# A change to a kernel

A Trainium2 kernel in Tile for eight cores. Each change is traced through the code before it is run; then its result is given, and at the end why.

## The inputs

From the reference program:

~~~python
D_MODEL = 2048
BATCH = 1
SEQ = 256
DEPTH = 1
HEAD_DIM = 128
N_HEADS_A = D_MODEL // (2 * HEAD_DIM)
N_KV_A = 2
N_HEADS_B = D_MODEL // (2 * HEAD_DIM)
N_KV_B = 2
N_HEADS = N_HEADS_A + N_HEADS_B
MIX_WIDTH = N_HEADS * HEAD_DIM
IDX_HEADS = 16
IDX_DIM = 64
TOPK_MAX = 256
WINDOW = 128
Q_BLOCK = 128
D_FF = 11 * D_MODEL // 4
CONV_WIDTH = 3
N_MOD = 6
EPS = 1e-6
NEG = -1e30
IN_WIDTH = (N_HEADS_A * HEAD_DIM + 2 * N_KV_A * HEAD_DIM + IDX_HEADS * IDX_DIM + IDX_DIM + IDX_HEADS
            + N_HEADS_B * HEAD_DIM + 2 * N_KV_B * HEAD_DIM)
kernel_name = "hymba_dsa_swa_sink_alibi_convffn_adaln"
_drawn_inputs = setup_float32
def setup_float32(seed: int = 0) -> dict:
    key = jax.random.key(0)
    ks = jax.random.split(key, 16)
    f32 = jnp.float32
    D = D_MODEL
    nrm = lambda k, shape, s: jax.random.normal(k, shape, f32) * s
    return {
        "x": nrm(ks[0], (BATCH, SEQ, D), 1.0),
        "c": nrm(ks[1], (BATCH, D), 1.0),
        "w_ada": nrm(ks[2], (DEPTH, D, N_MOD * D), 0.5 * D ** -0.5),
        "b_ada": nrm(ks[3], (DEPTH, N_MOD * D), 0.02),
        "g_mix": 1.0 + nrm(ks[4], (DEPTH, D), 0.02),
        "w_in": nrm(ks[5], (DEPTH, D, IN_WIDTH), D ** -0.5),
        "sinks": nrm(ks[6], (DEPTH, N_HEADS_B), 1.0),
        "w_o": nrm(ks[7], (DEPTH, MIX_WIDTH, D), MIX_WIDTH ** -0.5),
        "g_ffn": 1.0 + nrm(ks[8], (DEPTH, D), 0.02),
        "w_gate": nrm(ks[9], (DEPTH, D, D_FF), D ** -0.5),
        "w_up": nrm(ks[10], (DEPTH, D, D_FF), D ** -0.5),
        "conv_w": nrm(ks[11], (DEPTH, CONV_WIDTH, D_FF), CONV_WIDTH ** -0.5),
        "conv_b": nrm(ks[12], (DEPTH, D_FF), 0.02),
        "w_down": nrm(ks[13], (DEPTH, D_FF, D), D_FF ** -0.5),
        "g_final": 1.0 + nrm(ks[14], (D,), 0.02),
    }
def setup_float32(seed=0):
    import zlib
    import numpy as np
    out = dict(_drawn_inputs(seed))
    spreads = {}
    factors = {'g_mix': 3.582, 'sinks': 8.372, 'g_ffn': 8.0, 'conv_b': 23.875, 'g_final': 7.625}
    for name, (base, spread) in spreads.items():
        noise = np.random.default_rng([zlib.crc32(name.encode()), seed]).standard_normal(out[name].shape)
        drawn = base * np.exp(spread * noise) if base else spread * noise
        out[name] = __import__('jax').numpy.asarray(drawn.astype(out[name].dtype))
    for name, factor in factors.items():
        out[name] = (out[name] * factor).astype(out[name].dtype)
    return out
def setup_inputs():
    return {k: jnp.asarray(v).astype(jnp.bfloat16) for k, v in setup_float32(0).items()}
~~~

## The kernel

This version passes the check below.

~~~python
import ml_dtypes
import numpy as np
from concourse import mybir
import concourse.bass as bass
BF = mybir.dt.bfloat16
F32 = mybir.dt.float32
ALU = mybir.AluOpType
ACT = mybir.ActivationFunctionType
AX = mybir.AxisListType
ET = mybir.EngineType
CO = ("core_a", "core_b", "hbm")
GROUPS = [list(range(8))]
D = 2048
NEG = -1e30
EPS = 1e-6
PICKED = -3e38
QS = 128.0 ** -0.5
def input_shard_spec():
    return {
        "x": (None, CO, None),
        "w_gate": (None, None, CO),
        "w_up": (None, None, CO),
        "w_o": (None, None, CO),
    }
def _tables():
    bf = ml_dtypes.bfloat16
    slopes = (2.0 ** (-8.0 * np.arange(1, 17, dtype=np.float32) / 16)).astype(np.float32)
    sl = [slopes[0::2], slopes[1::2]]
    p = np.arange(128)
    ca = np.zeros((128, 160), np.float32)
    ca[:, :128] = np.eye(128)
    ca[p, 128 + p % 32] = 1.0
    cb = np.zeros((46, 512), np.float32)
    def parts(s):
        for row in range(3):
            part = s.astype(bf).astype(np.float32)
            yield row, part
            s = s - part
    for br in range(2):
        for g in range(2):
            o = (br * 2 + g) * 128
            cb[p % 32, o + p] = 1.0
            s = sl[br][g * 4 + p // 32]
            for row, part in parts(s):
                cb[40 + row, o + p] = part
            for row, part in parts(s * (p % 32)):
                cb[43 + row, o + p] = part
            cb[32 + g * 4 + p // 32, o + p] = 1.0
    per = np.zeros((8, 38, 2, 258), np.float32)
    j = np.arange(256)
    for r in range(8):
        t = 32 * r + np.arange(32)
        dist = t[:, None] - j[None, :]
        per[r, :32, 0, :256] = np.where(dist >= 0, 0.0, NEG)
        per[r, :32, 1, :256] = np.where((dist >= 0) & (dist < 128), 0.0, NEG)
        per[r, 32:35, :, :256] = j
        per[r, 32:35, 1, 256] = 32 * r
        per[r, 35:38, 1, 256] = 1.0
    par = np.zeros((8, 64, 2), np.float32)
    for r in range(8):
        par[r, :, r % 2] = 1.0
    return ca.astype(bf), cb.astype(bf), per.reshape(8, 38, 516).astype(bf), par
def kernel(tc, ins, outs):
    with tc.manual_schedule(engines={ET.PE, ET.Activation, ET.DVE, ET.SP}):
        _body(tc, ins, outs)
def _body(tc, ins, outs):
    nc = tc.nc
    out = outs[0][0]
    ca_np, cb_np, per_np, par_np = _tables()
    ca_d = nc.inline_tensor(ca_np, name="tabca")
    cb_d = nc.inline_tensor(cb_np, name="tabcb")
    per_d = nc.inline_tensor(per_np, name="tabcore")
    par_d = nc.inline_tensor(par_np, name="tabpar")
    apid = nc.scalar.partition_id()
    vpid = nc.vector.partition_id()
    gpid = nc.gpsimd.partition_id()
    AG = ("repeat", "R p f -> S p R f")
    A2A = ("rearrange", "R p S f -> S p R f")
    def opened(n, shared):
        return tc.collective(replica_groups=GROUPS, shared_outs=shared, sems=n)
    def send(cc, sem, o, i, kind):
        inc = cc.remote_dma_broadcast_einops(o, i, remote_sem=sem, **{kind[0]: kind[1]})
        return inc, cc.last_trigger
    def after(inst, deps):
        for d in deps:
            tc.add_manual_dep(inst.ins, d.ins.name, mybir.DependencyInfo(mybir.DependencyClass.Sync, mybir.DependencyReason.DATA), reason="load order")
    def ld(o, i, deps=()):
        inst = nc.sync.dma_start(out=o, in_=i)
        after(inst, deps)
        return inst
    with (
        tc.sbuf_pool(name="w", bufs=1) as wp,
        tc.sbuf_pool(name="sb", bufs=1) as sb,
        tc.psum_pool(name="ps", bufs=8) as pp,
    ):
        def ps(dt=F32):
            n = 512 if dt == F32 else 1024
            return pp.tile([128, n], dt, name="ps", tag="ps")
        def pre_table(func):
            nc.scalar.activation(out=junk[:], in_=one[:], func=func)
        def warm(n, src=None):
            p = ps()
            for _ in range(n):
                nc.tensor.matmul(p[:, 0:512], lhsT=ca[:, 0:128], rhs=wkv[:, 0:4, :] if src is None else src, start=True, stop=True)
        one = sb.tile([128, 1], F32, name="one")
        nc.vector.memset(one[:], 1.0)
        epst = sb.tile([128, 1], F32, name="epst")
        nc.vector.memset(epst[:], EPS)
        junk = sb.tile([128, 1], F32, name="junk")
        moda = sb.tile([128, 8, 3], F32, name="moda")
        shia = sb.tile([128, 8, 2], F32, name="shia")
        xTt = sb.tile([128, 16, 292], BF, name="xTt", tag="h", bufs=3)
        xTa = xTt[:].rearrange("p k c -> p (k c)")[:, 0:4096].rearrange("p (r k t) -> p r k t", r=8, k=16)
        xTav = xTa.rearrange("p r k t -> p r (k t)")
        qia = sb.tile([128, 8, 2, 32], BF, name="qia")
        qiav = qia[:].rearrange("p s h t -> p s (h t)")
        kxa = sb.tile([128, 8, 2, 32], BF, name="kxa")
        kxav = kxa[:].rearrange("p r e t -> p r (e t)")
        kva = sb.tile([128, 8, 256], BF, name="kva")
        qa = sb.tile([128, 8, 2, 32], BF, name="qa")
        qav = qa[:].rearrange("p s h t -> p s (h t)")
        oall = [sb.tile([128, 8, 256], BF, name=f"oa{br}") for br in range(2)]
        ya = [sb.tile([128, 8, 258], BF, name=f"ya{j}", tag="y4", bufs=2) for j in range(2)]
        sa = sb.tile([128, 8, 2], F32, name="sa")
        kr = sb.tile([80, 8, 33], F32, name="kr")
        col1 = opened(13, [moda[:], shia[:], xTav, kr[:], qiav, kxav, kva[:], qav, oall[0][:], oall[1][:], ya[0][:], ya[1][:], sa[:]])
        cc1 = col1.__enter__()
        free = list(cc1.sems)
        def post(o, i, kind):
            sem = free.pop(0)
            inc, trig = send(cc1, sem, o, i, kind)
            return sem, inc, o
        def arrive(*posts):
            for sem, inc, o in posts:
                cc1.wait_inc(sem, inc, acquire=[o])
        ca = sb.tile([128, 160], BF, name="ca")
        ld(ca[:], ca_d[:, :])
        cin = sb.tile([128, 16], BF, name="cin")
        ld(cin[:], ins["c"][0].rearrange("(p k) -> p k", k=16))
        x32t = wp.tile([128, 16, 256], BF, name="x32", tag="wa", bufs=4)
        x32 = x32t[0:32].rearrange("p k c -> p (k c)")[:, 0:2048]
        ld(x32, ins["x"][0])
        pid = nc.sync.partition_id()
        pre_table(ACT.Exp)
        rows = sb.tile([14, 128], BF, name="rows")
        nc.scalar.dma_start(
            out=rows[0:12, :],
            in_=ins["b_ada"][0].rearrange("(m r j p) -> m r j p", m=6, r=8, j=2)[:, bass.ds(apid, 1), :, :],
        )
        nc.scalar.dma_start(out=rows[12:14, :], in_=ins["g_mix"][0][bass.ds(apid * 256, 256)].rearrange("(j p) -> j p", j=2))
        wada = ins["w_ada"][0].rearrange("(p k) (m n) -> p k m n", k=16, m=6)
        wa = {}
        def load_ada(m, deps=(), hs=(0, 1)):
            if 0 in hs:
                wa[m] = wp.tile([128, 16, 256], BF, name=f"wa{m}", tag="wa", bufs=4)
            for h in hs:
                ld(wa[m][:, h * 8:h * 8 + 8, :], wada[:, h * 8:h * 8 + 8, m, bass.ds(pid * 256, 256)], deps if h == hs[0] else ())
        load_ada(1)
        win = ins["w_in"][0].rearrange("(k p) n -> p k n", p=128)
        wkr = wp.tile([128, 2, 80], BF, name="wkr")
        ld(wkr[:], win[:, bass.ds(pid * 2, 2), 2560:2640])
        load_ada(0)
        wqi = wp.tile([128, 16, 128], BF, name="wqi", tag="wqi")
        def load_qi(k0, k1, deps=()):
            ld(wqi[:, k0:k1, :], win[:, k0:k1, bass.ds(pid * 128 + 1536, 128)], deps)
        load_qi(0, 8)
        per = sb.tile([46, 2, 258], BF, name="per")
        nc.vector.memset(per[32:46], 0.0)
        onesf = sb.tile([128, 128], F32, name="onesf")
        nc.vector.memset(onesf[:], 1.0)
        onesb = sb.tile([128, 128], BF, name="onesb")
        nc.vector.memset(onesb[:], 1.0)
        ones = onesb[:, 0:1]
        ident = ca[:, 0:128]
        px0 = ps(BF)
        for k in range(16):
            nc.tensor.transpose(px0[:, k * 32:k * 32 + 32], x32[:, k * 128:k * 128 + 128], ident[0:32, 0:32])
        xs = sb.tile([128, 16, 32], BF, name="xs")
        nc.vector.tensor_copy(xs[:].rearrange("p k t -> p (k t)"), px0[:, 0:512])
        ce = sb.tile([128, 16], F32, name="ce")
        nc.scalar.activation(out=ce[:], in_=cin[:], func=ACT.Exp, scale=-1.0)
        nc.vector.tensor_scalar(out=ce[:], in0=ce[:], scalar1=1.0, scalar2=None, op0=ALU.add)
        nc.vector.reciprocal(out=ce[:], in_=ce[:])
        nc.vector.tensor_tensor(out=ce[:], in0=cin[:], in1=ce[:], op=ALU.mult)
        sc = sb.tile([128, 16, 2], BF, name="sc")
        nc.vector.tensor_copy(sc[:, :, 0], ce[:])
        nc.vector.tensor_tensor(out=sc[:, :, 1], in0=ce[:], in1=sc[:, :, 0], op=ALU.subtract)
        pre_table(ACT.Sqrt)
        vec = sb.tile([128, 18], F32, name="vec")
        identf = sb.tile([128, 128], F32, name="identf")
        self32 = sb.tile([128, 32], F32, name="self32")
        def ada_mm(m, hs=(0, 1), p=None):
            p = ps() if p is None else p
            for h in hs:
                for j in range(2):
                    for k in range(h * 8, h * 8 + 8):
                        nc.tensor.matmul(p[:, 2 * j:2 * j + 2], lhsT=wa[m][:, k, j * 128:j * 128 + 128], rhs=sc[:, k, :],
                                         start=(h + j + k == 0), stop=(k == 15), skip_group_check=True)
            return p
        def ada_out(p, m, dst, gain=None):
            q = sb.tile([128, 2, 2], F32, name="adq", bufs=2)
            nc.vector.tensor_copy(q[:].rearrange("p j c -> p (j c)"), p[:, 0:4])
            nc.vector.tensor_tensor(out=q[:, :, 0], in0=q[:, :, 0], in1=q[:, :, 1], op=ALU.add)
            last = nc.vector.tensor_tensor(out=(dst if gain is None else q[:, :, 1]), in0=q[:, :, 0], in1=vec[:, 2 * m:2 * m + 2], op=ALU.add)
            if gain is not None:
                last = nc.vector.scalar_tensor_tensor(out=dst, in0=q[:, :, 1], scalar=1.0, in1=vec[:, gain:gain + 2], op0=ALU.add, op1=ALU.mult)
            return last
        def ada(m, dst, gain=None):
            return ada_out(ada_mm(m), m, dst, gain)
        mod2 = sb.tile([128, 2], F32, name="mod2")
        WW = sb.tile([128, 16, 292], BF, name="WW", tag="h", bufs=3)
        mod = sb.tile([128, 3], F32, name="mod")
        nc.vector.memset(mod[:, 2:3], 0.0)
        nc.scalar.activation(out=WW[0:32].rearrange("p k c -> p (k c)")[:, 0:2048], in_=x32, func=ACT.Square, accum_out=mod[0:32, 2:3])
        p1 = ada_mm(1)
        pv = ps(BF)
        nc.tensor.transpose(pv[:, 0:14], rows[:], ident[0:14, 0:14])
        nc.vector.tensor_copy(vec[:, 0:14], pv[:, 0:14])
        lastm = ada_out(p1, 1, mod[:, 0:2], gain=12)
        pmod = post(moda[:], mod[:], AG)
        px = post(xTav, xs[:].rearrange("p k t -> p (k t)"), AG)
        nc.vector.tensor_copy(identf[:], ident)
        nc.vector.tensor_copy(self32[:], ca[:, 128:160])
        load_qi(8, 12, [lastm])
        load_qi(12, 16)
        wkv = wp.tile([128, 16, 128], BF, name="wkv")
        def load_kv(h, deps=()):
            ld(wkv[:, h * 8:h * 8 + 8, :], win[:, h * 8:h * 8 + 8, bass.ds(pid * 128 + (pid // 4) * 2128 + 1024, 128)], deps)
        load_kv(0)
        perv = per_d[:, :, :].rearrange("r p (b j) -> r p b j", b=2)[bass.ds(pid, 1)].rearrange("r p b j -> (r p) b j")
        ld(per[0:32], perv[0:32])
        ld(per[40:46], perv[32:38])
        ld(per[32:40, 1, 256:257], ins["sinks"][0].rearrange("(h o) -> h o", o=1))
        gfr = sb.tile([128, 256], BF, name="gfr")
        ld(gfr[:], ins["g_final"][bass.ds(pid * 256, 256)].partition_broadcast(128))
        par = sb.tile([64, 2], F32, name="par")
        ld(par[:], par_d[:, :, :][bass.ds(pid, 1)].rearrange("r p c -> (r p) c"))
        cb = sb.tile([46, 512], BF, name="cb")
        ld(cb[:], cb_d[:, :])
        wks = sb.tile([128, 2, 2, 80], BF, name="wks")
        for j in range(2):
            nc.scalar.activation(out=wks[:, 0, j, :], in_=wkr[:, j, :], func=ACT.Copy, scale=mod[:, j:j + 1])
            nc.vector.scalar_tensor_tensor(out=wks[:, 1, j, :], in0=wkr[:, j, :], scalar=mod[:, j:j + 1], in1=wks[:, 0, j, :], op0=ALU.mult, op1=ALU.subtract)
        p0 = ada_mm(0)
        lastm0 = ada_out(p0, 0, mod2[:])
        psh = post(shia[:], mod2[:], AG)
        sho = sb.tile([128, 2, 2], BF, name="sho")
        nc.vector.tensor_copy(sho[:, :, 0], mod2[:])
        nc.vector.tensor_tensor(out=sho[:, :, 1], in0=mod2[:], in1=sho[:, :, 0], op=ALU.subtract)
        warm(8, wa[1][:, 0:2, :])
        arrive(pmod)
        acol = moda[:, :, 0:2]
        def asc(k):
            return moda[:, k // 2, k % 2:k % 2 + 1]
        Wh, Wl = WW[:, :, 0:128], WW[:, :, 128:256]
        def whi(k):
            nc.scalar.activation(out=Wh[:, k, :], in_=wqi[:, k, :], func=ACT.Copy, scale=asc(k))
        def wlo(k):
            nc.vector.scalar_tensor_tensor(out=Wl[:, k, :], in0=wqi[:, k, :], scalar=asc(k), in1=Wh[:, k, :], op0=ALU.mult, op1=ALU.subtract)
        hT = sb.tile([128, 16, 292], BF, name="hT", tag="h", bufs=3)
        ALL = slice(0, 257)
        def hk(k, eng):
            o = hT[:, k, 0:256].rearrange("p (r t) -> p r t", r=8)
            if eng is nc.scalar:
                nc.scalar.activation(out=o, in_=xTa[:, :, k, :], func=ACT.Copy, scale=asc(k))
            else:
                eng.tensor_scalar(out=o, in0=xTa[:, :, k, :], scalar1=asc(k), scalar2=None, op0=ALU.mult)
        pqi = ps()
        def mqi(k):
            for e, part in enumerate((Wh, Wl)):
                nc.tensor.matmul(pqi[:, 0:256], lhsT=part[:, k, :], rhs=xTa[:, :, k, :], start=(k == 0 and e == 0), stop=(k == 15 and e == 1))
        rs8 = sb.tile([32, 8], F32, name="rs8")
        nc.scalar.activation(out=rs8[:], in_=moda[0:32, :, 2:3].rearrange("p r o -> p (r o)"), func=ACT.Sqrt, scale=1.0 / D, bias=epst[0:32, :])
        nc.vector.reciprocal(out=rs8[:], in_=rs8[:])
        dss = sb.tile([32, 8, 32], F32, name="dss", tag="dss")
        nc.vector.tensor_tensor(out=dss[:], in0=self32[0:32].unsqueeze(1).broadcast_to([32, 8, 32]), in1=rs8[:].unsqueeze(2).broadcast_to([32, 8, 32]), op=ALU.mult)
        rstd_b = sb.tile([128, 256], F32, name="rstd_b")
        for k in range(8):
            whi(k)
            wlo(k)
        arrive(px)
        for k in (7, 8):
            hk(k, nc.gpsimd)
        for k in (0, 1, 2):
            hk(k, nc.scalar)
        xTo = sb.tile([128, 2, 8, 1, 32], BF, name="xTo")
        for j in range(2):
            nc.vector.tensor_copy(xTo[:, j], xTa[:, :, bass.ds(vpid * 2 + j, 1), :])
        for k in (3, 4, 5, 6):
            hk(k, nc.vector)
        for k in range(4):
            mqi(k)
        pki = ps()
        for j in range(2):
            for e in range(2):
                nc.tensor.matmul(pki[0:80, 0:256], lhsT=wks[:, e, j, :], rhs=xTo[:, j].rearrange("p r o t -> p (r o t)"), start=(j + e == 0), stop=(j + e == 2), skip_group_check=True)
        for j in range(2):
            nc.tensor.matmul(pki[0:80, 256:258], lhsT=wkr[:, j, :], rhs=sho[:, j, :], start=False, stop=(j == 1), skip_group_check=True)
        pss = ps()
        nc.tensor.matmul(pss[:, 0:256], lhsT=onesf[0:32, :], rhs=dss[:].rearrange("p r t -> p (r t)"), start=True, stop=True)
        for k in range(4, 8):
            mqi(k)
        for k in range(8, 10):
            whi(k)
            wlo(k)
        pks = sb.tile([80, 8, 33], F32, name="pks")
        nc.scalar.copy(out=pks[:, :, 1:33], in_=pki[0:80, 0:256].rearrange("p (s t) -> p s t", s=8))
        nc.scalar.copy(out=rstd_b[:], in_=pss[:, 0:256])
        lastpk = nc.vector.tensor_reduce(out=pks[:, :, 0], in_=pki[0:80, 256:258].unsqueeze(1).broadcast_to([80, 8, 2]), axis=AX.X, op=ALU.add)
        pkr = post(kr[:], pks[:], A2A)
        load_kv(1, [lastpk])
        wq = wp.tile([128, 16, 256], BF, name="wq", tag="wq")
        def load_q(h, deps=()):
            ld(wq[:, h * 8:h * 8 + 8, :], win[:, h * 8:h * 8 + 8, bass.ds(pid * 256 + (pid // 4) * 1616, 256)], deps)
        load_q(0)
        load_q(1)
        for k in (9, 10, 11, 12, 13):
            hk(k, nc.gpsimd)
        arrive(psh)
        shc = sb.tile([128, 16, 2], BF, name="shc")
        shf = shia[:].rearrange("p r j -> p (r j)")
        nc.vector.tensor_copy(shc[:, :, 0], shf)
        nc.vector.tensor_tensor(out=shc[:, :, 1], in0=shf, in1=shc[:, :, 0], op=ALU.subtract)
        nc.vector.tensor_copy(hT[:, :, 256], shf)
        pb = ps()
        def mpb(ks):
            for k in ks:
                nc.tensor.matmul(pb[:, 0:2], lhsT=wqi[:, k, :], rhs=shc[:, k, :], start=(k == 0), stop=(k == 15))
        mqi(8)
        mqi(9)
        mpb(range(12))
        for k in range(10, 16):
            whi(k)
            wlo(k)
            mqi(k)
            if k == 12:
                mpb(range(12, 16))
        for k in (14, 15):
            hk(k, nc.scalar)
        qi = sb.tile([128, 256], F32, name="prj", bufs=3)
        c = sb.tile([128, 1], F32, name="bw", bufs=4)
        arrive(pkr)
        kc = sb.tile([80, 33], F32, name="kc")
        nc.vector.tensor_reduce(out=c[:], in_=pb[:, 0:2], axis=AX.X, op=ALU.add)
        nc.vector.tensor_reduce(out=kc[:], in_=kr[:].rearrange("p r c -> p c r"), axis=AX.X, op=ALU.add)
        nc.vector.tensor_tensor(out=kc[:, 1:33], in0=kc[:, 1:33], in1=rstd_b[0:80, bass.ds(vpid * 32, 32)], op=ALU.mult)
        nc.vector.tensor_tensor(out=qi[:], in0=pqi[:, 0:256], in1=rstd_b[:], op=ALU.mult)
        qis = sb.tile([128, 8, 2, 32], BF, name="qis")
        q3 = qi[:].rearrange("p (s t) -> p s t", s=8)
        half = [slice(0, 64), slice(64, 128)]
        kx = sb.tile([128, 2, 32], BF, name="kx")
        for h in range(2):
            nc.scalar.activation(out=kx[half[h], 0, :], in_=kc[0:64, 1:33], func=ACT.Identity, bias=kc[0:64, 0:1])
        nc.scalar.activation(out=qis[half[0], :, 0, :], in_=q3[half[0]], func=ACT.Identity, bias=c[half[0], :])
        pre_table(ACT.Exp)
        nc.vector.tensor_scalar(out=qis[half[1], :, 1, :], in0=q3[half[1]], scalar1=c[half[1], :], scalar2=None, op0=ALU.add)
        for h in range(2):
            nc.vector.scalar_tensor_tensor(out=kx[half[h], 1, :], in0=kc[0:64, 1:33], scalar=kc[0:64, 0:1], in1=kx[half[h], 0, :], op0=ALU.add, op1=ALU.subtract)
        pkx = post(kxav, kx[:].rearrange("p e t -> p (e t)"), AG)
        for h in (1, 0):
            hp, lp = half[h], half[1 - h]
            lastq = nc.vector.scalar_tensor_tensor(out=qis[lp, :, h, :], in0=q3[hp], scalar=c[hp, :], in1=qis[hp, :, h, :], op0=ALU.add, op1=ALU.subtract)
        pqia = post(qiav, qis[:].rearrange("p s h t -> p s (h t)"), A2A)
        rowsb = sb.tile([4, 128], BF, name="rowsb")
        ld(rowsb[0:2, :], ins["g_ffn"][0].rearrange("(r j p) -> r j p", r=8, j=2)[bass.ds(pid, 1)].rearrange("r j p -> (r j) p"))
        ld(rowsb[2:4, :], ins["g_final"].rearrange("(r j p) -> r j p", r=8, j=2)[bass.ds(pid, 1)].rearrange("r j p -> (r j) p"))
        cvr = sb.tile([4, 704], BF, name="cvr")
        ld(cvr[0:3, :], ins["conv_w"][0][:, bass.ds(pid * 704, 704)])
        ld(cvr[3:4, :], ins["conv_b"][:, bass.ds(pid * 704, 704)])
        wgu = wp.tile([128, 16, 1408], BF, name="wgu")
        wgv = ins["w_gate"][0].rearrange("(k p) n -> p k n", p=128)
        wuv = ins["w_up"][0].rearrange("(k p) n -> p k n", p=128)
        def load_gu(lo, hi, src, slo, deps=(), hs=(0, 1), n=8):
            for h in hs:
                ld(wgu[:, h * n:h * n + n, lo:hi], src[:, h * n:h * n + n, slo:slo + hi - lo], deps if h == hs[0] else ())
        wown = sb.tile([80, 2, 32], BF, name="wown")
        wsrc = kc[64:80, 1:33]
        nc.vector.tensor_scalar(out=wown[64:80, 0, :], in0=wsrc, scalar1=kc[64:80, 0:1], scalar2=None, op0=ALU.add)
        nc.vector.scalar_tensor_tensor(out=wown[64:80, 1, :], in0=wsrc, scalar=kc[64:80, 0:1], in1=wown[64:80, 0, :], op0=ALU.add, op1=ALU.subtract)
        pkv = ps()
        def kvmm(ks):
            for k in ks:
                nc.tensor.matmul(pkv[:, 0:257], lhsT=wkv[:, k, :], rhs=hT[:, k, ALL], start=(k == 0), stop=(k == 15))
        pqh = [ps(), ps()]
        def qmm(h, ks):
            for k in ks:
                nc.tensor.matmul(pqh[h][:, 0:257], lhsT=wq[:, k, h * 128:h * 128 + 128], rhs=hT[:, k, ALL], start=(k == 0), stop=(k == 15))
        kvmm(range(16))
        pw = ps()
        for e in range(2):
            nc.tensor.matmul(pw[0:32, 0:16], lhsT=wown[64:80, e, :], rhs=ca[64:80, 64:80], start=(e == 0), stop=(e == 1))
        def finq(p, scale=QS):
            raw = sb.tile([128, 258], F32, name="gs", bufs=2)
            nc.scalar.activation(out=raw[:, 0:257], in_=p[:, 0:257], func=ACT.Copy, scale=scale)
            nc.gpsimd.tensor_tensor(out=raw[:, 0:256], in0=raw[:, 0:256], in1=rstd_b[:], op=ALU.mult)
            return raw[:, 256:257], raw[:, 0:256]
        kvs = sb.tile([128, 256], BF, name="kvs")
        fc, fv = finq(pkv, 1.0)
        qmm(0, range(6))
        arrive(pkx, pqia)
        wsel = sb.tile([128, 4], F32, name="wsel")
        for h in range(4):
            nc.vector.tensor_copy(wsel[h * 32:h * 32 + 32, :], pw[0:32, 0:16].rearrange("p (c h) -> p c h", h=4)[:, :, h])
        selw = sb.tile([128, 2, 32], F32, name="selw")
        for c4 in range(2):
            nc.vector.tensor_scalar(out=selw[:, c4, :], in0=self32[:], scalar1=wsel[:, 2 + c4:3 + c4], scalar2=None, op0=ALU.mult)
        psc = ps()
        nc.tensor.matmul(psc[0:32, 0:256], lhsT=ca[0:32, 0:32], rhs=per[0:32, 0, 0:256], start=True, stop=False)
        sps = []
        for c4 in range(4):
            p = ps()
            qv = qia[:, 2 * c4:2 * c4 + 2, :, :]
            for e in range(2):
                nc.tensor.matmul(p[:, 0:256], lhsT=qv, rhs=kxa[:, :, e, :], start=(e == 0), stop=(e == 1))
            sps.append(p)
        rw = [sb.tile([128, 256], F32, name="rw", bufs=4) for _ in range(4)]
        nc.vector.tensor_scalar(out=rw[0][:], in0=sps[0][:, 0:256], scalar1=0.0, scalar2=wsel[:, 0:1], op0=ALU.max, op1=ALU.mult)
        for c4 in (1, 2, 3):
            nc.scalar.activation(out=rw[c4][:], in_=sps[c4][:, 0:256], func=ACT.Relu)
        lastkv = nc.scalar.activation(out=kvs[:], in_=fv, func=ACT.Identity, bias=fc)
        pkva = post(kva[:], kvs[:], AG)
        load_ada(2, [lastq])
        wo = wp.tile([128, 16, 256], BF, name="wo", tag="wo")
        wov = ins["w_o"][0].rearrange("(k p) n -> p k n", p=128)
        ld(wo[:, 8:16, :], wov[:, 8:16, :])
        load_ada(4, [lastkv], (0,))
        load_ada(4, (), (1,))
        nc.vector.scalar_tensor_tensor(out=rw[0][:], in0=rw[1][:], scalar=wsel[:, 1:2], in1=rw[0][:], op0=ALU.mult, op1=ALU.add)
        qmm(0, range(6, 11))
        nc.tensor.matmul(psc[0:32, 0:256], lhsT=selw[:, 0, :], rhs=rw[2][:], start=False, stop=False)
        nc.tensor.matmul(psc[0:32, 0:256], lhsT=self32[:], rhs=rw[0][:], start=False, stop=False)
        nc.tensor.matmul(psc[0:32, 0:256], lhsT=selw[:, 1, :], rhs=rw[3][:], start=False, stop=True)
        qmm(0, range(11, 16))
        qmm(1, range(16))
        work = sb.tile([32, 256], F32, name="work")
        m8 = sb.tile([32, 8, 8], F32, name="m8")
        def topk(rounds):
            for r in rounds:
                cur = psc[0:32, 0:256] if r == 0 else work[:]
                nc.vector.max(out=m8[:, r, :], in_=cur)
                nc.vector.match_replace(out=work[:], in_to_replace=m8[:, r, :], in_values=cur, imm_value=PICKED)
        qs = sb.tile([128, 8, 2, 32], BF, name="qs")
        def qfin(h, c, qf):
            return nc.scalar.activation(out=qs[:, :, h, :], in_=qf.rearrange("p (s t) -> p s t", s=8), func=ACT.Identity, bias=c)
        f0 = finq(pqh[0])
        qfin(0, *f0)
        f1 = finq(pqh[1])
        lastqq = qfin(1, *f1)
        arrive(pkva, post(qav, qs[:].rearrange("p s h t -> p s (h t)"), A2A))
        ld(wo[:, 0:8, :], wov[:, 0:8, :], [lastqq])
        load_ada(3)
        def load_g0(k0, k1, deps=()):
            ld(wgu[:, k0:k1, 0:256], wgv[:, k0:k1, 0:256], deps)
        load_g0(0, 2)
        mv = sb.tile([128, 8], F32, name="mv")
        topk(range(0, 4))
        xT = sb.tile([128, 2, 256], F32, name="xT", tag="xT")
        for j in range(2):
            nc.scalar.copy(out=xT[:, j].rearrange("p (r o t) -> p r o t", r=8, o=1), in_=xTa[:, :, bass.ds(apid * 2 + j, 1), :])
        osend, lg, P, PT, nms, dens, pts = {}, {}, {}, {}, {}, {}, {}
        for br in range(2):
            osend[br] = sb.tile([128, 8, 32], BF, name=f"os{br}")
        ON = [(br, g) for br in (1, 0) for g in range(2)]
        mb = sb.tile([32, 256], BF, name="mb")
        def logits(br, g):
            R0 = br * 4 + g * 2
            nc.tensor.matmul(lg[br, g][:, 0:256], lhsT=qa[:, R0:R0 + 2, :, :], rhs=kva[:, br * 4 + g, :], start=False, stop=(br == 1), skip_group_check=True)
        def lconst(br, g):
            lg[br, g] = ps()[:, 0:256 + br]
            o = (br * 2 + g) * 128
            nc.tensor.matmul(lg[br, g], lhsT=cb[0:46, o:o + 128], rhs=per[0:46, br, 0:256 + br], start=True, stop=False, skip_group_check=True)
        def picked(g):
            nc.tensor.matmul(lg[0, g][:, 0:256], lhsT=cb[0:32, g * 128:g * 128 + 128], rhs=mb[:], start=False, stop=True, skip_group_check=True)
        def rowmax(br, g):
            nm = nms[br, g] = sb.tile([128, 1], F32, name="nm", bufs=4)
            nc.vector.tensor_reduce(out=nm[:], in_=lg[br, g], axis=AX.X, op=ALU.max, negate=True)
        def exps(br, g):
            P[br, g] = sb.tile([128, 258], BF, name="P", bufs=4)
            den = dens[br, g] = sb.tile([128, 1], F32, name="den", bufs=4)
            nc.scalar.activation(out=P[br, g][:, 0:256 + br], in_=lg[br, g], func=ACT.Exp, bias=nms[br, g][:], accum_out=den[:])
        def scalep(br, g):
            nc.vector.reciprocal(out=dens[br, g][:], in_=dens[br, g][:])
            nc.vector.tensor_scalar(out=P[br, g][:, 0:256], in0=P[br, g][:, 0:256], scalar1=dens[br, g][:], scalar2=None, op0=ALU.mult)
        def turn(br, g):
            pts[br, g] = ps(BF)
            for i in range(2):
                nc.tensor.transpose(pts[br, g][:, i * 128:i * 128 + 128], P[br, g][:, i * 128:i * 128 + 128], ident)
        def ptcopy(br, g, act):
            PT[br, g] = sb.tile([128, 2, 128], BF, name="PT", bufs=4)
            o, i = PT[br, g][:].rearrange("p i c -> p (i c)"), pts[br, g][:, 0:256]
            if act:
                nc.scalar.copy(out=o, in_=i)
            else:
                nc.vector.tensor_copy(o, i)
        def values(br, g, act):
            po = ps()
            for i in range(2):
                nc.tensor.matmul(po[:, 0:128], lhsT=vn[:, br, g, i, :], rhs=PT[br, g][:, i, :], start=(i == 0), stop=(i == 1))
            o, i = osend[br][:, g * 4:g * 4 + 4, :].rearrange("p h t -> p (h t)"), po[:, 0:128]
            return nc.scalar.copy(out=o, in_=i) if act else nc.vector.tensor_copy(o, i)
        vn = sb.tile([128, 2, 2, 2, 128], BF, name="vn")
        for br in (1, 0):
            p = ps(BF)
            for g in range(2):
                for i in range(2):
                    o = (g * 2 + i) * 128
                    nc.tensor.transpose(p[:, o:o + 128], kva[:, br * 4 + 2 + g, i * 128:i * 128 + 128], ident)
            nc.scalar.copy(out=vn[:, br].rearrange("p g i d -> p (g i d)"), in_=p[:, 0:512])
        pvb = ps(BF)
        nc.tensor.transpose(pvb[:, 0:4], rowsb[:], ident[0:4, 0:4])
        nc.scalar.copy(out=vec[:, 14:18], in_=pvb[:, 0:4])
        for br, g in ON:
            lconst(br, g)
        warm(4)
        for br, g in ON:
            logits(br, g)
        p2a = ada_mm(2)
        cvt = sb.tile([128, 6, 5], F32, name="cvt")
        pc = ps(BF)
        for f in range(6):
            w = 128 if f < 5 else 64
            nc.tensor.transpose(pc[0:w, f * 4:f * 4 + 4], cvr[:, f * 128:f * 128 + w], ident[0:4, 0:4])
        topk(range(4, 7))
        rowmax(1, 0)
        cur7 = work[:]
        nc.vector.max(out=m8[:, 7, :], in_=cur7)
        rowmax(1, 1)
        nc.vector.match_replace(out=work[:], in_to_replace=m8[:, 7, :], in_values=cur7, imm_value=PICKED)
        exps(1, 0)
        exps(1, 1)
        nc.scalar.copy(out=cvt[:, 0:5, 0:4], in_=pc[:, 0:20].rearrange("p (f c) -> p f c", c=4))
        nc.scalar.copy(out=cvt[0:64, 5, 0:4], in_=pc[0:64, 20:24])
        warm(2)
        nc.vector.tensor_scalar(out=mb[:], in0=work[:], scalar1=-2e38, scalar2=NEG, op0=ALU.is_gt, op1=ALU.mult)
        scalep(1, 0)
        scalep(1, 1)
        for g in range(2):
            picked(g)
        turn(1, 0)
        turn(1, 1)
        warm(2)
        rowmax(0, 0)
        rowmax(0, 1)
        ptcopy(1, 0, True)
        ptcopy(1, 1, True)
        exps(0, 0)
        exps(0, 1)
        values(1, 0, False)
        lastb = values(1, 1, False)
        poB = post(oall[1][:], osend[1][:].rearrange("p h t -> p (h t)"), AG)
        load_g0(2, 5, [lastb])
        p4a = ada_mm(4)
        warm(1)
        for g in range(2):
            scalep(0, g)
            turn(0, g)
        for g in range(2):
            ptcopy(0, g, g == 0)
        for g in range(2):
            lasto = values(0, g, g == 0)
        poA = post(oall[0][:], osend[0][:].rearrange("p h t -> p (h t)"), AG)
        p3a = ada_mm(3)
        arrive(poB, poA)
        pre_table(ACT.Sqrt)
        load_g0(5, 9, [lasto])
        load_g0(9, 12)
        load_g0(12, 16)
        ada_out(p2a, 2, mv[:, 0:2])
        ada_out(p4a, 4, mv[:, 2:4], gain=14)
        ada_out(p3a, 3, mv[:, 4:6])
        ga = sb.tile([128, 2], F32, name="ga")
        nc.vector.tensor_tensor(out=ga[:], in0=mv[:, 0:2], in1=mv[:, 2:4], op=ALU.mult)
        xa = [sb.tile([128, 256], F32, name="prj", bufs=3) for _ in range(2)]
        for j in range(2):
            nc.vector.tensor_scalar(out=xa[j][:], in0=xT[:, j, :], scalar1=mv[:, 2 + j:3 + j], scalar2=None, op0=ALU.mult)
        nc.vector.tensor_reduce(out=cvt[:, 0:5, 4], in_=cvt[:, 0:5, 0:3], axis=AX.X, op=ALU.add)
        nc.vector.tensor_reduce(out=cvt[0:64, 5, 4:5], in_=cvt[0:64, 5, 0:3], axis=AX.X, op=ALU.add)
        x1 = sb.tile([128, 2, 256], F32, name="x1")
        ys = sb.tile([128, 2, 258], BF, name="ys")
        sq = sb.tile([128, 2, 256], BF, name="sq", tag="sq")
        pm = [ps(), ps()]
        def mixmm(j, br, hs=range(8)):
            for h in hs:
                nc.tensor.matmul(
                    pm[j][:, 0:256], lhsT=wo[:, br * 8 + h, j * 128:j * 128 + 128],
                    rhs=oall[br][:].rearrange("p r (h t) -> p r h t", h=8)[:, :, h, :],
                    start=(br == 1 and h == 0), stop=(br == 0 and h == 7))
        mixmm(0, 1)
        mixmm(1, 1)
        for j in range(2):
            nc.vector.tensor_copy(ys[:, j, 256:258], mv[:, 4 + j:5 + j].broadcast_to([128, 2]))
        s1 = sb.tile([128, 2], F32, name="s1")
        py = []
        for j in range(2):
            mixmm(j, 0)
            lasty = nc.vector.scalar_tensor_tensor(out=ys[:, j, 0:256], in0=pm[j][:, 0:256], scalar=ga[:, j:j + 1], in1=xa[j][:], op0=ALU.mult, op1=ALU.add)
            nc.vector.scalar_tensor_tensor(out=x1[:, j, :], in0=pm[j][:, 0:256], scalar=mv[:, j:j + 1], in1=xT[:, j, :], op0=ALU.mult, op1=ALU.add)
            nc.scalar.activation(out=sq[:, j, :], in_=x1[:, j, :], func=ACT.Square)
            py.append(post(ya[j][:], ys[:, j, :], AG))
        warm(3)
        arrive(*py)
        def gu(p, col, j, Rs=range(8)):
            for R in Rs:
                nc.tensor.matmul(p[:, 0:258], lhsT=wgu[:, 2 * R + j, col:col + 128], rhs=ya[j][:, R, :], start=(j == 0 and R == 0), stop=(j == 1 and R == 7))
        pgu = {}
        for f in range(2):
            pgu[f] = (ps(), ps())
        gu(pgu[0][0], 0, 0, range(7))
        p = ps()
        for i in range(2):
            for j in range(2):
                nc.tensor.matmul(p[:, i:i + 1], lhsT=sq[:, j, i * 128:i * 128 + 128], rhs=ones, start=(j == 0), stop=(j == 1))
        lasts = nc.vector.tensor_copy(s1[:], p[:, 0:2])
        py.append(post(sa[:], s1[:], AG))
        arrive(py[-1])
        col1.__exit__(None, None, None)
        load_gu(704, 960, wuv, 0, [lasty], range(2), 4)
        load_gu(704, 960, wuv, 0, [lasts], range(2, 4), 4)
        load_gu(256, 704, wgv, 256, (), range(4), 4)
        load_gu(960, 1408, wuv, 256, (), range(4), 4)
        wd = []
        wdn = ins["w_down"][0]
        wdv = wdn.rearrange("(r q) n -> q r n", r=8)
        def load_wd(f, deps=()):
            if f % 2 == 0:
                wd.append(wp.tile([128, 2, 8, 256], BF, name=f"wd{f // 2}", tag="wa", bufs=4))
            if f < 4:
                ld(wd[f // 2][:, f % 2].rearrange("p r c -> p (r c)"), wdn[bass.ds(pid * 704 + f * 128, 128), :], deps)
            elif f == 4:
                ld(wd[2][:, 0], wdv[512:640, :, bass.ds(pid * 256, 256)], deps)
            else:
                for e in range(2):
                    ld(wd[2][e * 64:e * 64 + 64, 1, 0:4, :], wdn.rearrange("(r e q) n -> e q r n", e=2, q=704)[e][640:704, :, bass.ds(pid * 256, 256)], deps)
        PARTS = [(64 * n, 64) for n in range(4)]
        hb = [sb.tile([128, 16, 292], BF, name=f"hb{i}", tag="h", bufs=3)[:].rearrange("p k c -> p (k c)") for i in range(3)]
        aall = {4 + i: hb[0][:, i * 2048:i * 2048 + 2048].rearrange("p (r t) -> p r t", r=8) for i in range(2)}
        qsend, qrecv = ([hb[i][:, n * 1024:n * 1024 + 1024].rearrange("p (r t) -> p r t", r=8) for n in range(4)] for i in (1, 2))
        fa = [wp.tile([128, 8, 256], BF, name="fa0", tag="wq"), wp.tile([128, 8, 256], BF, name="fa1", tag="wo")]
        fs = [sb.tile([128, 256], BF, name=f"fs{q}") for q in range(2)]
        fsum = [sb.tile([128, 1], F32, name=f"fsum{q}") for q in range(2)]
        HALF = [slice(0, 64), slice(64, 128)]
        ssa = [sb.tile([128, 8, 1], F32, name=f"ssa{q}") for q in range(2)]
        col2 = opened(12, [ssa[0][:], ssa[1][:], aall[4], aall[5]] + qrecv + [fa[q][h] for q in range(2) for h in HALF])
        cc2 = col2.__enter__()
        free2 = list(cc2.sems)
        def post2(o, i, kind):
            sem = free2.pop(0)
            inc, trig = send(cc2, sem, o, i, kind)
            return sem, inc, o
        def arrive2(*posts):
            for sem, inc, o in posts:
                cc2.wait_inc(sem, inc, acquire=[o])
        rb = sb.tile([128, 256], F32, name="rb")
        pa, lasta, ats = [], [], []
        sgs, bts = {}, {}
        def gate_part(f, pg, mid=None, last=None):
            w = 128 if f < 5 else 64
            gs = sb.tile([128, 258], F32, name="gs", bufs=2)
            bt = bts[f] = sb.tile([128, 2], F32, name="bt", bufs=3)
            nc.vector.tensor_tensor(out=gs[0:w, 2:258], in0=pg[0:w, 0:256], in1=rb[0:w, :], op=ALU.mult)
            nc.vector.tensor_scalar(out=gs[0:w, 0:2], in0=pg[0:w, 256:258], scalar1=-1.0, scalar2=None, op0=ALU.mult)
            nc.vector.tensor_scalar(out=bt[0:w, 0:1], in0=pg[0:w, 256:257], scalar1=cvt[0:w, f, 4:5], scalar2=cvt[0:w, f, 3:4], op0=ALU.mult, op1=ALU.add)
            cv = sgs[f] = sb.tile([128, 256], F32, name="cv", bufs=3)
            nc.scalar.activation(out=cv[0:w, :], in_=gs[0:w, 2:258], func=ACT.Identity, scale=cvt[0:w, f, 2:3], bias=bt[0:w, 0:1])
            if mid is not None:
                nc.vector.tensor_copy(wg5[:, :, mid * 64:mid * 64 + 64], wgu[:, :, mid * 704 + 640:mid * 704 + 704])
            nc.vector.scalar_tensor_tensor(out=cv[0:w, :], in0=gs[0:w, 1:257], scalar=cvt[0:w, f, 1:2], in1=cv[0:w, :], op0=ALU.mult, op1=ALU.add)
            nc.vector.scalar_tensor_tensor(out=cv[0:w, :], in0=gs[0:w, 0:256], scalar=cvt[0:w, f, 0:1], in1=cv[0:w, :], op0=ALU.mult, op1=ALU.add)
            if last is not None:
                last()
            nc.scalar.activation(out=cv[0:w, :], in_=cv[0:w, :], func=ACT.Silu)
        def up_part(f, pu):
            w = 128 if f < 5 else 64
            bt, sg = bts[f], sgs[f]
            us = sb.tile([128, 256], F32, name="us", bufs=2)
            nc.vector.tensor_tensor(out=us[0:w, :], in0=pu[:, 0:256], in1=rb[128 - w:128, :], op=ALU.mult)
            nc.vector.tensor_copy(bt[0:w, 1:2], pu[:, 256:257])
            at = sb.tile([128, 256], BF, name=f"a{f}") if f < 5 else a5
            if f == 5:
                for e in range(2):
                    sgm = sb.tile([128, 256], F32, name="prj", bufs=3)
                    nc.scalar.activation(out=sgm[0:64, :], in_=sg[0:64, :], func=ACT.Copy, scale=par[:, e:e + 1])
                    la = nc.vector.scalar_tensor_tensor(out=at[e * 64:e * 64 + 64, :], in0=us[0:64, :], scalar=bt[0:64, 1:2], in1=sgm[0:64, :], op0=ALU.add, op1=ALU.mult)
                lasta.append(la)
                return
            lasta.append(nc.vector.scalar_tensor_tensor(out=at[:], in0=us[0:w, :], scalar=bt[0:w, 1:2], in1=sg[0:w, :], op0=ALU.add, op1=ALU.mult))
            ats.append(at)
            if f > 3:
                pa.append(post2(aall[f], at[:], AG))
        for b in range(2):
            if b == 0:
                for j in range(2):
                    for Rs in (range(7), (7,)):
                        for f in range(2):
                            if f + j > 0 or len(Rs) == 1:
                                gu(pgu[f][0], f * 128, j, Rs)
            else:
                for R in range(0, 8, 2):
                    for f in range(2):
                        for j in range(2):
                            gu(pgu[f][1], 704 + f * 128, j, (R, R + 1))
                    if R == 0:
                        tot = sb.tile([128, 2], F32, name="tot")
                        nc.vector.tensor_reduce(out=tot[:], in_=sa[:].rearrange("p r i -> p i r"), axis=AX.X, op=ALU.add)
                        nc.scalar.activation(out=tot[:], in_=tot[:], func=ACT.Sqrt, scale=1.0 / D, bias=epst[:])
                        nc.vector.reciprocal(out=tot[:], in_=tot[:])
                        th = sb.tile([128, 2, 2], BF, name="th")
                        nc.vector.tensor_copy(th[:, 0, :], tot[:])
                        nc.vector.tensor_tensor(out=th[:, 1, :], in0=tot[:], in1=th[:, 0, :], op=ALU.subtract)
                        dg = sb.tile([128, 2, 2, 128], BF, name="dg", tag="dss")
                        for e in range(2):
                            nc.vector.tensor_tensor(out=dg[:, e], in0=ident.unsqueeze(1).broadcast_to([128, 2, 128]), in1=th[:, e, :].unsqueeze(2).broadcast_to([128, 2, 128]), op=ALU.mult)
                        pr = ps()
                        for e in range(2):
                            nc.tensor.matmul(pr[:, 0:256], lhsT=onesb[:], rhs=dg[:, e].rearrange("p i t -> p (i t)"), start=(e == 0), stop=(e == 1))
                        nc.scalar.copy(out=rb[:], in_=pr[:, 0:256])
                        pre_table(ACT.Silu)
                        for f in range(2):
                            gate_part(f, pgu[f][0])
        for f in range(2):
            up_part(f, pgu[f][1][:, :])
        for f in range(4):
            load_wd(f)
        a5 = sb.tile([128, 256], BF, name="a5")
        def tiles_mm(cols):
            p = [ps() for _ in cols]
            for R in range(0, 8, 2):
                for q, col in zip(p, cols):
                    for j in range(2):
                        gu(q, col, j, (R, R + 1))
            return p
        F3 = (2, 3, 4)
        wg5 = wp.tile([128, 16, 128], BF, name="wg5", tag="wqi")
        pg3 = dict(zip(F3, tiles_mm([f * 128 for f in F3])))
        pu3 = {f: tiles_mm([704 + f * 128])[0] for f in F3}
        gate_part(2, pg3[2], 0)
        gate_part(3, pg3[3], 1)
        up_part(2, pu3[2][:, :])
        gate_part(4, pg3[4])
        up_part(3, pu3[3][:, :])
        up_part(4, pu3[4][:, :])
        load_ada(5)
        load_wd(4, [lasta[4]])
        p5 = ps()
        for j in range(2):
            for R in range(8):
                nc.tensor.matmul(p5[:, 0:258], lhsT=wg5[:, 2 * R + j, :], rhs=ya[j][:, R, :], start=(j + R == 0), stop=(j == 1 and R == 7))
        pq = []
        def spread(n):
            for s in range(0, 8, 4):
                p = ps()
                for f in range(4):
                    for i in range(8):
                        nc.tensor.matmul(p[:, i * 64:i * 64 + 64], lhsT=wd[f // 2][:, f % 2, s + i // 2, i % 2 * 128:i % 2 * 128 + 128], rhs=ats[f][:, n * 64:n * 64 + 64],
                                         start=(f + i == 0), stop=(f == 3), skip_group_check=True)
                sent = nc.scalar.copy(out=qsend[n][:, s:s + 4, :], in_=p[:, 0:512].rearrange("p (s t) -> p s t", s=4))
            pq.append(post2(qrecv[n], qsend[n], A2A))
            return sent
        gate_part(5, p5, last=lambda: spread(0))
        up_part(5, p5[64:128, :])
        x2 = sb.tile([128, 2, 256], BF, name="x2")
        sqj = sb.tile([128, 256], F32, name="prj", bufs=3)
        fo = wp.tile([128, 2, 8, 256], BF, name="fo", tag="wa", bufs=4)
        def down(p, n, fr):
            t0, w = PARTS[n]
            for f in fr:
                for R in range(8 if f < 5 else 4):
                    for j in range(2):
                        nc.tensor.matmul(p[:, j * w:j * w + w], lhsT=wd[2][:, f % 2, R, j * 128:j * 128 + 128], rhs=aall[f][:, R if f < 5 else 2 * R, t0:t0 + w],
                                         start=(f == 4 and R + j == 0), stop=(f == 5 and R == 3), skip_group_check=True)
        def resid(n):
            tk = slice(64 * n, 64 * n + 64)
            for j in range(2):
                nc.vector.scalar_tensor_tensor(out=x2[:, j, tk], in0=pd[n][:, j * 64:j * 64 + 64], scalar=mv[:, 6 + j:7 + j], in1=x1[:, j, tk], op0=ALU.mult, op1=ALU.add)
        def turned(n):
            tk = slice(64 * n, 64 * n + 64)
            pf = [ps(BF), ps(BF)]
            for p in pf:
                for j in range(2):
                    nc.tensor.transpose(p[0:64, j * 128:j * 128 + 128], x2[:, j, tk], ident)
            return pf
        def owner(n, pf):
            q, hp = n // 2, HALF[n % 2]
            nc.scalar.activation(out=sqj[hp, :], in_=pf[0][0:64, 0:256], func=ACT.Square, accum_out=fsum[q][hp, :])
            nc.vector.tensor_tensor(out=fs[q][hp, :], in0=pf[1][0:64, 0:256], in1=gfr[0:64, :], op=ALU.mult)
            first = [post2(ssa[q][:], fsum[q][:], AG)] if n % 2 else []
            return first + [post2(fa[q][hp], fs[q][hp, :], AG)]
        r3 = [sb.tile([128, 1], F32, name=f"r3{q}") for q in range(2)]
        def rsum(q):
            nc.vector.tensor_reduce(out=r3[q][:], in_=ssa[q][:].rearrange("p r o -> p (r o)"), axis=AX.X, op=ALU.add)
        def rroot(q):
            nc.scalar.activation(out=r3[q][:], in_=r3[q][:], func=ACT.Sqrt, scale=1.0 / D, bias=epst[:])
        def rinv(q):
            nc.vector.reciprocal(out=r3[q][:], in_=r3[q][:])
        def store(q, rows, r0, r1, act=False):
            o = fo[rows, q, r0:r1, :]
            i = fa[q][rows, r0:r1, :]
            if act:
                nc.scalar.activation(out=o, in_=i, func=ACT.Copy, scale=r3[q][rows, :])
            else:
                nc.vector.tensor_scalar(out=o, in0=i, scalar1=r3[q][rows, :], scalar2=None, op0=ALU.mult)
            t0 = q * 128 + rows.start
            (nc.scalar if act else nc.sync).dma_start(out=out[t0:t0 + rows.stop - rows.start, r0 * 256:r1 * 256].rearrange("p (r c) -> p r c", c=256), in_=o)
        def gather(n):
            arrive2(pq[n])
            qsum = sb.tile([128, 2, 64], F32, name="qsum", bufs=4)
            nc.vector.tensor_reduce(out=qsum[:].rearrange("p j t -> p (j t)"), in_=qrecv[n].rearrange("p r t -> p t r"), axis=AX.X, op=ALU.add)
            return qsum
        def update(n, qsum):
            tk = slice(n * 64, n * 64 + 64)
            for j in range(2):
                nc.scalar.activation(out=qsum[:, j, :], in_=qsum[:, j, :], func=ACT.Copy, scale=mv[:, 6 + j:7 + j])
            nc.gpsimd.tensor_tensor(out=x1[:, :, tk], in0=qsum[:], in1=x1[:, :, tk], op=ALU.add)
        spread(1)
        pa.append(post2(aall[5], a5[:], AG))
        pre_table(ACT.Sqrt)
        load_wd(5, [spread(2)])
        spread(3)
        q3 = [gather(0), gather(1)]
        arrive2(*pa)
        a5e = aall[5].rearrange("p (r e) t -> p r e t", e=2)
        nc.vector.tensor_tensor(out=a5e[:, :, 0, :], in0=a5e[:, :, 0, :], in1=a5e[:, :, 1, :], op=ALU.add)
        ada(5, mv[:, 6:8])
        q3.append(gather(2))
        for n in range(3):
            update(n, q3[n])
        pd = [ps() for _ in range(4)]
        for f in (4, 5):
            for n in range(2):
                down(pd[n], n, [f])
        down(pd[2], 2, [4, 5])
        resid(0)
        resid(1)
        t0 = turned(0)
        g0 = owner(0, t0)
        t1 = turned(1)
        down(pd[3], 3, [4])
        arrive2(pq[3])
        for r in range(8):
            nc.tensor.matmul(pd[3][:, 0:128], lhsT=ident, rhs=qrecv[3][:, r, :], start=False, stop=False, skip_group_check=True)
        down(pd[3], 3, [5])
        resid(2)
        g1 = owner(1, t1)
        t2 = turned(2)
        resid(3)
        g2 = owner(2, t2)
        t3 = turned(3)
        arrive2(g1[0])
        rsum(0)
        rroot(0)
        rinv(0)
        g3 = owner(3, t3)
        ALLP = slice(0, 128)
        arrive2(g0[0], g1[1])
        store(0, ALLP, 0, 4)
        store(0, ALLP, 4, 8)
        arrive2(g3[0])
        rsum(1)
        rroot(1)
        rinv(1)
        arrive2(g2[0], g3[1])
        store(1, ALLP, 0, 4)
        store(1, ALLP, 6, 8, True)
        store(1, ALLP, 4, 6)
        col2.__exit__(None, None, None)
~~~

## The check

Each version is built for the chip and then run in the instruction-level simulator with its race detector on. The run must end, and the outputs must be finite and agree with the reference within bounds. A version can fail by a data race, a semaphore race, a deadlock, NaN or inf, wrong values, a read of memory that it has not written, or a refusal by the build. The simulator fills memory that was never written with NaN and refuses most reads of bytes that still belong to an earlier tile. Tile gives a tile its slot at its first write; tiles of one tag take their slots in the order in which the code first writes them, while other ready work may be reordered; a deadlock over slots is found when the kernel is built.

## Change 1, to the kernel above

~~~diff
--- before.py
+++ after.py
@@ -767,7 +767,7 @@
                 for R in range(8 if f < 5 else 4):
                     for j in range(2):
                         nc.tensor.matmul(p[:, j * w:j * w + w], lhsT=wd[2][:, f % 2, R, j * 128:j * 128 + 128], rhs=aall[f][:, R if f < 5 else 2 * R, t0:t0 + w],
-                                         start=(f == 4 and R + j == 0), stop=(f == 5 and R == 3), skip_group_check=True)
+                                         start=(n < 3 and f == 4 and R + j == 0), stop=(f == 5 and R == 3), skip_group_check=True)
         def resid(n):
             tk = slice(64 * n, 64 * n + 64)
             for j in range(2):
@@ -826,18 +826,17 @@
             update(n, q3[n])
         pd = [ps() for _ in range(4)]
         for f in (4, 5):
-            for n in range(2):
+            for n in range(3):
                 down(pd[n], n, [f])
-        down(pd[2], 2, [4, 5])
         resid(0)
         resid(1)
         t0 = turned(0)
         g0 = owner(0, t0)
+        arrive2(pq[3])
+        for r in range(8):
+            nc.tensor.matmul(pd[3][:, 0:128], lhsT=ident, rhs=qrecv[3][:, r, :], start=(r == 0), stop=False, skip_group_check=True)
         t1 = turned(1)
         down(pd[3], 3, [4])
-        arrive2(pq[3])
-        for r in range(8):
-            nc.tensor.matmul(pd[3][:, 0:128], lhsT=ident, rhs=qrecv[3][:, r, :], start=False, stop=False, skip_group_check=True)
         down(pd[3], 3, [5])
         resid(2)
         g1 = owner(1, t1)
~~~

### Trace

1. The diff, hunk by hunk.
- `down`: `start` gains `n < 3 and`; for n = 3 no matmul of `down` carries start. Touches `pd[0..3]`, tag `ps`.
- The loop over f in (4, 5): `range(2)` becomes `range(3)`, and `down(pd[2], 2, [4, 5])` goes. PE order changes for `pd[2]`.
- `arrive2(pq[3])` and the eight identity matmuls into `pd[3]` move ahead of `t1 = turned(1)`, with `start=(r == 0)`; the old copy after `down(pd[3], 3, [4])` goes.

2. Start flags on `pd[3]`. Before: `down(pd[3], 3, [4])` with R = 0, j = 0 started on columns 0:64; j = 1 wrote 64:128 without start, finding cleared bits. After: r = 0 writes columns 0:128, 128 partitions, start true. The Trainium skill's PSUM page says the first matmul clears the bits of the whole 2 KiB bank over the written quadrants, then overwrites and sets its own. So 0:128 is set by r = 0. r = 1..7 add. `down` f = 4: R 0..7, j 0..1, no start, adds. f = 5: R 0..3, stop at R = 3 for both j. The sum is the identity sum plus the two down parts, as before. The column layout is j*64 + t; `qrecv[3][:, r, :]` is [128, 128], with sender index i%2 giving j: `p[:, i*64...]` reshapes to s, t=128, so column = j*64 + t. It matches.

3. Flags on `pd[0..2]`. n = 0, 1, 2 with f == 4 and R + j == 0 start; each in its own bank (a [128, 512] fp32 tile is 2 KiB). For f = 4 the PE order is n = 0, 1, 2, then f = 5. Does interleaving clear another group's bits? The banks differ, so no.

4. Slots of tag `ps`, bufs=8. First-write order before: `pd[0]`, `pd[1]`, `pd[2]`, the two of `turned(0)`, the two of `turned(1)`, `pd[3]`, `turned(2)`, `turned(3)`. After: `pd[0]`, `pd[1]`, `pd[2]`, `turned(0)` two, `pd[3]`, `turned(1)` two: eight in all. Next come `turned(2)` two, needing two freed slots. `pd[0]` is released after `resid(0)`, `pd[1]` after `resid(1)`, `turned(0)` after `owner(0)`. `turned(2)` can take the slots of `pd[0]` and `pd[1]`; `turned(3)` those of the two `turned(0)` tiles (after `owner(0)`). No reader of these waits on a later writer. Earlier tiles (`spread`, `ada(5)`) are consumed before.

5. Does `pd[3]`'s slot creation earlier block anything? It takes the sixth slot after `pd[0]`; its predecessor eight back is an ada or `spread` tile, or p5, whose readers come earlier in every queue. Counting back from `pd[3]`: turned(0) two, `pd` three, ada(5) one, spread(3) second, spread(3) first: read by ScalarE copies that lie before. Closed.

6. The wait `arrive2(pq[3])`. `pq` is filled by `spread(0..3)`, all four posted before `q3`. `gather(n)` waited 0, 1, 2; index 3 is waited once, still once, in both versions. Can the wait, now earlier, block its own sender? The A2A was sent after `spread(3)`, before every wait here. Does it now stand ahead of something another core needs for that post? `owner(0)`'s post `g0` precedes it in code and depends only on `turned(0)`; `pq[3]` on every core precedes all of it. No cycle.

7. Order of posts and semaphores. `free2` has twelve: `post2` calls: `pa` for f = 4, `pq` 0, `pq` 1, `pa` 5, `pq` 2, `pq` 3 (six), then g0 one, g1 two, g2 one, g3 two: twelve. Call order is unchanged across cores, and `free2.pop(0)` goes in the same sequence.

8. Data before the matmuls: who writes `qrecv[3]`? It is in `hb[2]`, opened as a shared out, written by remote cores and acquired by `arrive2` with `acquire=[o]`, o being `qrecv[3]`. The eight matmuls follow in code, so the acquire orders them. `ident` is `ca`, loaded long before. Is the lhsT/rhs legal: bf16 [128,128] by [128,128], 128 columns out: the same operands.

9. `down(pd[2], 2, [4])` before f = 5 reads `aall[4]`, `wd[2][:, 0]`; f = 5 reads `wd[2][:, 1, 0:4]` and `a5e` even entries. `arrive2(*pa)` and the DVE add come before. `resid(2)` still follows both parts and still reads `pd[2]`, `x1` columns 128:192, updated in `update(2)`.

10. `resid(3)` reads `pd[3]` after f = 5; `x1` for n = 3 is not updated by `update`, and the identity sum supplies it through `mv`. Consistent: one count of each share.

11. Forecast: a pass. The riskiest new access is the identity matmul with start at r = 0 opening `pd[3]`; it closes because all 128 columns used later get written there before any `down`, and `acquire=[o]` precedes it.

Verdict before the run: it passes the check (chance of passing: 93 in 100).

### Result

The version passed the check.

## Why change 1 passed

A near version read memory that it had not written, or went out of bounds:

~~~text
concourse.bass_interp.WorkerFailure: Worker process crashed during simulation: 1 (exit code 1), 3 (exit code 1), 4 (exit code 1), 5 (exit code 1), 7 (exit code 1), 8 (exit code 1)
Worker 1 raised RuntimeError: Attempt to read data for psum tensor ps_1612 (id: 70) accessed memory that's potentially conflicting with
- ps_1482 (line 98, id: 64)
(The other workers' errors are in this exception's `raised`, and on stderr.)
~~~

From that version to this one:

~~~diff
--- before.py
+++ after.py
@@ -768,5 +768,5 @@
                     for j in range(2):
                         nc.tensor.matmul(p[:, j * w:j * w + w], lhsT=wd[2][:, f % 2, R, j * 128:j * 128 + 128], rhs=aall[f][:, R if f < 5 else 2 * R, t0:t0 + w],
-                                         start=(f == 4 and R + j == 0), stop=(f == 5 and R == 3), skip_group_check=True)
+                                         start=(n < 3 and f == 4 and R + j == 0), stop=(f == 5 and R == 3), skip_group_check=True)
         def resid(n):
             tk = slice(64 * n, 64 * n + 64)
@@ -835,5 +835,5 @@
         arrive2(pq[3])
         for r in range(8):
-            nc.tensor.matmul(pd[3][:, 0:128], lhsT=ident, rhs=qrecv[3][:, r, :], start=False, stop=False, skip_group_check=True)
+            nc.tensor.matmul(pd[3][:, 0:128], lhsT=ident, rhs=qrecv[3][:, r, :], start=(r == 0), stop=False, skip_group_check=True)
         t1 = turned(1)
         down(pd[3], 3, [4])
~~~

The weak point is the first write to `pd[3]`. Before the change, that was `down(pd[3], 3, [4])`, whose R = 0, j = 0 matmul carried start. Now the eight identity matmuls come first. `start=(r == 0)` opens the bank, and `n < 3 and` stops `down` from opening it again.

The deciding rule is on the Trainium skill's PSUM page: a start matmul clears the written bits of the whole 2 KiB bank over the quadrants it writes, then overwrites. A matmul without start adds wherever a bit is set. Here r = 0 covers columns 0:128 on all 128 partitions, so r = 1..7 and all of `down` add to it.

The near version differs only in these two flags. Its r = 0 had `start=False`, so it asked to add to what the bank's previous occupant left, and the simulator refused that read. The message fits: the tile read, `ps_1612`, conflicts with `ps_1482`. It names neither by role, but its ids match the count of `ps()` calls in the code: the 70th is `pd[3]` and the 64th is the first tile of `spread(3)`, which by first writes stands eight before `pd[3]`.

Its second flag was also wrong, though not run to that point: `down` with start at f = 4, R + j = 0 would clear the bank's bits. Columns 0:64 and then 64:128 would be overwritten, losing the identity sum. `acquire=[o]` on `qrecv[3]` orders the moved reads.

On a chip. No chip run of this version is shown, and a pass in the simulator leaves that open.

The trace in hindsight. The forecast was right, and step 2 decided it, with step 10 confirming that each share is counted once. No step's finding is false; the ordinal in step 5 is one off, since `pd[3]` is the fifth first write after `pd[0]` and the sixth counting it. The recount agrees: eight tiles from `pd[0]` to the second of `turned(1)`, `spread(3)`'s first tile eight back from `pd[3]`, and twelve `post2` calls for twelve semaphores. Step 6 asked whether the earlier wait could block; by default the wait declaration executes nothing, and the later reads of `qrecv[3]` wait, which leaves its finding intact. The result settles its doubt about a cycle for the simulator's check, and the slots of steps 4 and 5 for the build.

To carry over. When matmuls that accumulate into one PSUM tile are reordered, check that the matmul now issued first carries start, and that no later matmul in that bank and quadrants still carries it before the sum is complete.
